# A change to a kernel

A Trainium2 kernel in raw Bass. Each change is traced through the code before it is run; then its result is given, and at the end why.

## The inputs

From the reference program:

~~~python
D_MODEL = 1024
BATCH = 1
SEQ = 512
DEPTH = 2
RET_HEADS = 4
RET_QK_DIM = 128
RET_V_DIM = 256
RET_QK_W = RET_HEADS * RET_QK_DIM
RET_V_W = RET_HEADS * RET_V_DIM
RET_CHUNK = 128
ROPE_BASE = 10000.0
POOL_WINDOWS = (2, 4, 8, 16)
POOL_GROUPS = 4
POOL_GROUP_DIM = D_MODEL // 8
POOL_W = POOL_GROUPS * POOL_GROUP_DIM
N_BRANCH = 2
IN_W = 2 * RET_QK_W + 2 * RET_V_W + POOL_W + N_BRANCH * D_MODEL
IN_SPLITS = (RET_QK_W, 2 * RET_QK_W, 2 * RET_QK_W + RET_V_W, 2 * RET_QK_W + 2 * RET_V_W,
             2 * RET_QK_W + 2 * RET_V_W + POOL_W, 2 * RET_QK_W + 2 * RET_V_W + POOL_W + D_MODEL)
N_EXPERTS = 16
N_GROUPS = 4
EXPERTS_PER_GROUP = N_EXPERTS // N_GROUPS
TOP_K = 2
D_EXPERT = D_MODEL // 2
MOE_BLOCK = 256
EPS = 1e-6
kernel_name = "hybrid_retention_pool_grouped_moe_adaln"
_drawn_inputs = setup_inputs
def setup_inputs(seed: int = 0) -> dict:
    key = jax.random.key(seed)
    ks = jax.random.split(key, 20)
    f32 = jnp.float32
    nrm = lambda k, shape, sc: jax.random.normal(k, shape, f32) * sc
    return {
        "x": nrm(ks[0], (BATCH, SEQ, D_MODEL), 1.0),
        "c": nrm(ks[1], (BATCH, D_MODEL), 1.0),
        "w_ada": nrm(ks[2], (DEPTH, D_MODEL, 6 * D_MODEL), 0.5 * D_MODEL ** -0.5),
        "b_ada": nrm(ks[3], (DEPTH, 6 * D_MODEL), 0.02),
        "norm1_g": 1.0 + nrm(ks[4], (DEPTH, D_MODEL), 0.02),
        "norm2_g": 1.0 + nrm(ks[5], (DEPTH, D_MODEL), 0.02),
        "w_in": nrm(ks[6], (DEPTH, D_MODEL, IN_W), D_MODEL ** -0.5),
        "w_ret_o": nrm(ks[7], (DEPTH, RET_V_W, D_MODEL), RET_V_W ** -0.5),
        "pool_w": nrm(ks[8], (DEPTH, POOL_GROUPS, POOL_GROUP_DIM, POOL_GROUP_DIM), POOL_GROUP_DIM ** -0.5),
        "pool_scale": 1.0 + nrm(ks[9], (DEPTH, POOL_W), 0.1),
        "w_pool_o": nrm(ks[10], (DEPTH, POOL_W, D_MODEL), POOL_W ** -0.5),
        "w_out": nrm(ks[11], (DEPTH, D_MODEL, D_MODEL), D_MODEL ** -0.5),
        "w_router": nrm(ks[12], (D_MODEL, N_EXPERTS), D_MODEL ** -0.5),
        "b_router": nrm(ks[13], (N_EXPERTS,), 0.01),
        "w_e_gate": nrm(ks[14], (DEPTH, N_EXPERTS, D_MODEL, D_EXPERT), D_MODEL ** -0.5),
        "w_e_up": nrm(ks[15], (DEPTH, N_EXPERTS, D_MODEL, D_EXPERT), D_MODEL ** -0.5),
        "w_e_down": nrm(ks[16], (DEPTH, N_EXPERTS, D_EXPERT, D_MODEL), D_EXPERT ** -0.5),
        "final_g": 1.0 + nrm(ks[17], (D_MODEL,), 0.02),
    }
def setup_inputs(seed=0):
    import zlib
    import numpy as np
    out = dict(_drawn_inputs(seed))
    spreads = {}
    factors = {}
    for name, (base, spread) in spreads.items():
        noise = np.random.default_rng([zlib.crc32(name.encode()), seed]).standard_normal(out[name].shape)
        drawn = base * np.exp(spread * noise) if base else spread * noise
        out[name] = __import__('jax').numpy.asarray(drawn.astype(out[name].dtype))
    for name, factor in factors.items():
        out[name] = (out[name] * factor).astype(out[name].dtype)
    return out
~~~

## The kernel

This version passes the check below. Parts that the changes do not touch are left out, as marked.

~~~python
from contextlib import ExitStack
import numpy as np
import concourse.bass as bass
from concourse import mybir
F32 = mybir.dt.float32
F32R = mybir.dt.float32r
I32 = mybir.dt.int32
ALU = mybir.AluOpType
ACT = mybir.ActivationFunctionType
AX = mybir.AxisListType.X
P = 128
D = 1024
T = 512
DEPTH = 2
NT = T // P
HEADS = 4
DK = 128
DV = 256
WINDOWS = (2, 4, 8, 16)
NE = 16
NG = 4
EPS = 1e-6
CAP = 128
# ... lines 24 to 38 left out
RAW_SLOTS = 8
W_SLOTS = 4
# ... lines 41 to 61 left out
STREAM = layer_stream()
RAW_OF_W = {s[1]: r for r, s in enumerate(STREAM) if s[0] == "w"}
# ... lines 64 to 91 left out
def constants():
# ... lines 93 to 101 left out
    put("iota", np.tile(i, (P, 1)))
    diag, diag0, off = np.zeros((P, 4, P)), np.zeros((P, 4, 16)), np.zeros((P, 4, 16))
    for g, w in enumerate(WINDOWS):
        a = np.zeros((2 * P, 2 * P))
        for s in range(2 * P):
            lo = max(s + 1 - w, 0)
# ... lines 108 to 128 left out
    both = np.stack([np.concatenate([cos, cos], 1), np.concatenate([-sin, sin], 1)])
    return np.ascontiguousarray(both.reshape(2, NT, P, DK).transpose(2, 0, 1, 3).astype(np.float32))
def build(nc, w, x_in, c_in, consts, rotary, ada_rows, pool_w, pool_scale, final_g, out):
# ... lines 132 to 134 left out
    y_rows = nc.dram_tensor("y_rows", (2 * T, D), F32, kind="Internal").ap()
    h_tiles = h_rows.rearrange("(j t p) d -> t p j d", j=2, t=NT)
    y_tiles = y_rows.rearrange("(j t p) d -> t p j d", j=2, t=NT)
    with ExitStack() as ctx:
        def sem(name):
            return ctx.enter_context(nc.semaphore(name))
        at = (nc.sbuf_base + 63) // 64 * 64
        def region(kib):
            nonlocal at
            at += int(kib * 1024)
            return at - int(kib * 1024)
        def sb(name, shape, dtype, offset):
            return nc.alloc_sbuf_tensor_at(name, shape, dtype, offset=offset)
        raw = sb("raw", [P, RAW_SLOTS, 1024], F32, region(32))
        w_hi = sb("w_hi", [P, W_SLOTS, 1024], F32R, region(16))
# ... lines 150 to 155 stand in the diff
        q_rot = sb("q_rot", [P, NT, 512], F32, A)
        k_rot = sb("k_rot", [P, NT, 512], F32, A + 8192)
        qT = sb("qT", [P, HEADS, T], F32, A + 16384)
        kT = sb("kT", [P, HEADS, T], F32, A + 24576)
        yT_hi = sb("yT_hi", [P, 8, T], F32R, A)
        yT_lo = sb("yT_lo", [P, 8, T], F32R, A + 16384)
        xgT_hi = sb("xgT_hi", [P, 2, D], F32R, A + 8192)
        xgT_lo = sb("xgT_lo", [P, 2, D], F32R, A + 16384)
# ... lines 164 to 170 stand in the diff
        first_part = sb("first_part", [P, 4, 512], F32, A + 20480)
        o_hot = sb("o_hot", [P, 8, P], F32, A)
        o_x = sb("o_x", [P, D], F32, A + 4096)
        o_xT = sb("o_xT", [P, 8, P], F32, A + 8192)
        o_w = sb("o_w", [P, 1024], F32, A + 12288)
        o_sig = sb("o_sig", [P, 2, 256], F32, A + 16384)
# ... lines 177 to 179 left out
        B = region(16)
# ... lines 181 to 183 left out
        y_out = sb("y_out", [P, 2, D], F32, B)
# ... lines 185 to 213 left out
        def small(name, n, dtype=F32):
            return sb(name, [P, n], dtype, region(((n * 4 + 63) // 64) * 64 / 1024))
        router_at = B + 8192
        def router_small(name, n, dtype=F32):
            nonlocal router_at
            router_at += (n * 4 + 63) // 64 * 64
            return sb(name, [P, n], dtype, router_at - (n * 4 + 63) // 64 * 64)
# ... lines 221 to 237 left out
        probs = router_small("probs", 64)
        s4 = router_small("s4", 16)
        s4b = router_small("s4b", 16)
        rt = router_small("rt", 128)
        pairs = router_small("pairs", 96)
        lg_parts = router_small("lg_parts", T)
# ... lines 244 to 249 stand in the diff
        pos = router_small("pos", 80)
        ovn = router_small("ovn", 16)
        ovc = router_small("ovc", 32)
        ovd = router_small("ovd", 32)
        slotf = small("slotf", 8)
        posk = router_small("posk", 8)
# ... lines 256 to 259 left out
        ov_base = small("ov_base", 1)
# ... lines 261 to 267 left out
        def k(name):
            o, n = CONST_AT[name]
            return const[:, o:o + n]
        ps = ctx.enter_context(nc.psum_tensor("ps", [P, 8, 512], F32))
        ident = k("ident")
# ... lines 273 to 281 left out
        unit_free = sem("unit_free")
# ... lines 283 to 312 left out
        x_final = sem("x_final")
# ... lines 314 to 324 left out
        row_stored = [sem(f"row_stored{i}") for i in range(2)]
# ... lines 326 to 348 left out
        hidT_hi_ready = sem("hidT_hi_ready")
        hidT_lo_ready = sem("hidT_lo_ready")
# ... lines 351 to 356 stand in the diff
        ov_y = sem("ov_y")
        norm_done = sem("norm_done")
# ... lines 359 to 365 left out
        def w_done(l, q):
            return l * PROD + (q + 1 + W_SLOTS)
        def acc_value(l, g, t):
            return l * (4 * NGROUP) + (4 * g + t + 1 + 4)
# ... lines 370 to 375 stand in the diff
        def _(sp):
            def load(piece, s, used):
                sp.wait_ge(raw_used, used)
                if piece in UNUSED:
                    sp.sem_inc(landed[s], 16)
                    return
                sp.dma_start(raw[:, s], w[bass.ds(piece, 1)].rearrange("o p n -> (o p) n")).then_inc(landed[s], 16)
            def first_load(piece):
                if piece >= RAW_SLOTS:
                    sp.wait_ge(first_used, piece - RAW_SLOTS + 1)
                sp.dma_start(raw[:, piece % RAW_SLOTS], w[bass.ds(piece, 1)].rearrange("o p n -> (o p) n")
# ... lines 387 to 392 stand in the diff
            for piece in (PRE, PRE + 1, *range(PRE - ADA_PIECES, PRE), PRE + 2, PRE + 3):
# ... lines 394 to 397 left out
                first_load(piece)
# ... lines 399 to 406 stand in the diff
                        sp.wait_ge(w_used, w_done(l, MIX - 1))
                    else:
                        sp.wait_ge(logits_ready, l + 1)
                    first = PRE + RAW_MIX + RAW_SLOTS + 4 * i
                    sp.dma_start(ahead[:, 4 * i:4 * i + 4], w[bass.ds(l * RAW + first, 4)].rearrange("o p n -> p o n")
                                 ).then_inc(ahead_landed[i], 16)
                for s in range(RAW_SLOTS):
                    first = PRE + RAW_MIX + RAW_SLOTS + AHEAD + s
# ... lines 415 to 420 stand in the diff
            sp.wait_ge(out_stored, 16 * NT)
        def overflow_blocks(eng, l):
            apart(eng)
            start = eng.value_load(ov_range[0:1, 0:1], min_val=0, max_val=DEPTH * NOV)
# ... lines 425 to 430 left out
        def _(act):
# ... lines 432 to 436 left out
            act.dma_start(first_bias[0:1], ada_rows[0:4, 0:512].unsqueeze(0)).then_inc(first_rows_landed, 16)
# ... lines 438 to 443 left out
            def hi(l, q, r):
                act.wait_ge(landed[r % RAW_SLOTS], land_value(l, r))
                act.wait_ge(w_used, l * PROD + (q + 1))
                act.activation(w_hi[:, q % W_SLOTS], raw[:, r % RAW_SLOTS], ACT.Copy).then_inc(w_hi_ready, 1)
            def row_deviations(t):
                act.activation(squares[:], x[:, t], ACT.Square, accum_out=x_ss[:, t:t + 1])
                act.drain()
                act.activation(x_std[:, t:t + 1], x_ss[:, t:t + 1], ACT.Sqrt, bias=k("eps"),
                               scale=1.0 / D).then_inc(x_std_ready, 1)
# ... lines 453 to 460 left out
            def full_deviation(t):
                act.activation(x_std[:, t:t + 1], x_ss[:, t:t + 1], ACT.Sqrt, bias=x_ms0[:, t:t + 1],
                               scale=1.0 / D).then_inc(x_std_ready, 1)
            def x_copy(l, t, halves=(0, 1)):
                for j in halves:
                    n = 2 * t + j
                    act.wait_ge(unit_ready, unit_value(l, "h2", n))
                    act.activation(hT[:, 4 * j:4 * j + 4, t * P:(t + 1) * P],
                                   ps[:, 4 + (UNIT0["h2"] + n) % 2].rearrange("p (a b) -> p a b", a=4),
                                   ACT.Copy).then_inc(unit_free, 1)
            def last_parts_copy(l):
                act.wait_ge(parts_ready, l * 2 + 2)
                act.activation(lg_parts[:, 3 * P:T], ps[:, 1, 0:P], ACT.Copy).then_inc(parts_copied, 1)
            def unit_hi_half(l, name, n, dst, scale=1.0):
                act.wait_ge(unit_ready, unit_value(l, name, n))
                bank = 4 + (UNIT0[name] + n) % 2
                act.activation(dst, ps[:, bank].rearrange("p (a b) -> p a b", a=4) if len(dst.shape) == 3 else ps[:, bank],
                               ACT.Copy, scale=scale).then_inc(unit_hi, 1)
# ... lines 479 to 481 left out
            def retention_head(l, h):
                for n in range(3):
                    i = 3 * h + n
                    act.wait_ge(kv_used, l * 12 + (i + 1 + 2))
                    act.activation(state[:, n], kv_sum[:, n], ACT.Copy, scale=GAMMA_C[h]).then_inc(state_ready, 1)
# ... lines 487 to 502 left out
            def read_group(l, g):
                name = NAMES[g]
                for t in range(NT):
                    if name == "k":
                        copy_rows(l, "k", t)
                    elif name in ("v0", "v1"):
                        half = int(name[1])
                        acc_wait(l, g, t)
                        for j in range(2):
                            h = 2 * half + j
                            last = act.activation(y[:, t, h * DV:(h + 1) * DV], ps[:, t, j * DV:(j + 1) * DV],
                                                  ACT.Copy, scale=k("vscale")[:, h:h + 1])
                        last.then_inc(acc_free, 1)
                    elif name == "u":
# ... lines 517 to 520 left out
                        act.activation(u[:, t], ps[:, t], ACT.Copy).then_inc(acc_free, 1)
# ... lines 522 to 528 left out
                    elif name in ("ar0", "ar1"):
                        acc_wait(l, g, t)
                        if name == "ar1":
                            act.wait_ge(merged_add, l * 8 + (t + 1))
# ... lines 533 to 538 stand in the diff
                    head_deviations(l, 1)
                elif name == "R1":
                    for b in range(4, 8):
                        merged_high(l, b)
            def copy_rows(l, name, t):
# ... lines 544 to 546 left out
                act.activation(dst, ps[:, t], ACT.Copy).then_inc(acc_free, 1)
            def merged_high(l, b):
                act.wait_ge(merged_add, l * 8 + (b + 1))
                act.activation(hT_hi[:, b], merged[:, b // 4, b % 4], ACT.Copy).then_inc(merged_hi, 1)
            def during(l, name, j):
                if name == "q":
                    copy_rows(l, "q", j)
                elif name in ("v0", "v1"):
                    which, dst = ("q", qT) if name == "v0" else ("k", kT)
                    act.wait_ge(unit_ready, unit_value(l, which, j))
                    act.activation(dst[:, :, j * P:(j + 1) * P],
                                   ps[:, 4 + (UNIT0[which] + j) % 2].rearrange("p (a b) -> p a b", a=HEADS),
                                   ACT.Copy).then_inc(unit_free, 1)
# ... lines 560 to 569 left out
            def expert(l, e):
                E = l * NE + e
                q0 = l * PROD + e * EXP
                odd = e % 2
                last = e == NE - 1
                def hi_e(n):
# ... lines 576 to 582 left out
                    act.activation(w_hi[:, n % W_SLOTS], expert_piece(e, n), ACT.Copy).then_inc(w_hi_ready, 1)
                def sig(half):
                    act.wait_ge(w_used, q0 + (MIX + 4 * half + 4 + W_SLOTS))
                    act.activation(tmp[:, half, 0:256], ps[:, half, 0:256], ACT.Silu).then_inc(act_sig, 1)
                def hidT(half):
                    act.wait_ge(hidT_ready, E * 2 + (half + 1))
                    act.activation(hidT_hi[:, 256 * half:256 * half + 256], ps[:, 6 + half, 0:256],
                                   ACT.Copy).then_inc(hidT_hi_ready, 1)
# ... lines 591 to 608 left out
            def gathered_hi(E, slot):
                for j in range(2):
                    act.wait_ge(xgT_ready, E * 2 + (j + 1 + 2))
                    act.activation(xgT_hi[:, slot, 512 * j:512 * j + 512], ps[:, 4 + j], ACT.Copy).then_inc(xgT_hi_ready, 1)
            def first_row_copy(a):
                act.wait_ge(first_sum, a + 1)
                dst = (shift_row, scale_row)[a // 2]
                act.activation(dst[:, 512 * (a % 2):512 * (a % 2) + 512], ps[:, 4 + a], ACT.Copy).then_inc(first_copied, 1)
# ... lines 617 to 636 left out
            for l in range(DEPTH):
                if l:
                    for t in range(NT):
                        act.wait_ge(x_final, l * NT + (t + 1))
# ... lines 641 to 670 left out
                for e in range(NE):
                    if e == NE - 1:
                        act.wait_ge(ov_count_ready, l + 1)
                        before, count = overflow_blocks(act, l)
                    expert(l, e)
                with act.If(count > 0):
                    apart(act)
                    with act.Fori(0, count) as slot:
                        b = slot + before
# ... lines 680 to 682 left out
                        one.then_inc(ov_step, 1)
                        act.wait_ge(ov_y, b * 16 + 16)
# ... lines 685 to 698 stand in the diff
        @block.vector
        def _(v):
            v.sem_inc(raw_used, PRE + RAW_SLOTS)
            v.sem_inc(y_copied, 1)
# ... lines 703 to 716 left out
            v.tensor_copy(cond_wide[:], cond[:].unsqueeze(2).broadcast_to([P, 8, 32])).then_inc(cond_ready, 1)
            def lo(l, q, r):
                v.wait_ge(w_hi_ready, l * PROD + (q + 1))
                v.tensor_tensor(w_lo[:, q % W_SLOTS], raw[:, r % RAW_SLOTS], w_hi[:, q % W_SLOTS],
                                ALU.subtract).then_inc(raw_used, 1)
            def ada_products(j, slot, acc):
                for i in range(2):
# ... lines 724 to 731 left out
                    last = v.drain()
# ... lines 733 to 754 left out
            def inverse_deviation(before, t):
                v.wait_ge(x_std_ready, before + (t + 1))
                v.reciprocal(x_rs[:, t:t + 1], x_std[:, t:t + 1])
                v.drain()
            def first_tile_half(half):
# ... lines 760 to 764 left out
                v.tensor_tensor(h_nat[:, 0, cols], h_nat[:, 0, cols], shift_row[:, cols],
                                ALU.add).then_inc(h_ready if half else h1_half, 1)
            def norm_tile(l, which, name, t):
                if t == 0 and (l or which):
                    v.wait_ge(norm_rows, l * 64 + 32 * which)
                if t >= 2 and which == 0:
                    v.wait_ge(unit_ready, unit_value(l, name, 2 * (t - 2) + 1))
                h = h2[t] if which else h_nat[:, t % 2]
                inverse_deviation(l * 8 + 4 * which, t)
                v.scalar_tensor_tensor(h[:, 0:D], x[:, t], x_rs[:, t:t + 1], scale_row[:], ALU.mult, ALU.mult)
                v.drain()
                v.tensor_tensor(h[:, 0:D], h[:, 0:D], shift_row[:], ALU.add).then_inc(h_ready, 1)
            def norm_lo(l, name, t):
                for j in range(2):
                    unit_lo_half(l, name, 2 * t + j, hT_hi, hT_lo, t, j)
# ... lines 780 to 790 left out
            def read_group(l, g):
                name = NAMES[g]
                for t in range(NT):
                    if name in ("g0", "g1"):
                        pair = int(name[1])
# ... lines 796 to 827 left out
            def retention_pair(l, h0):
# ... lines 829 to 846 left out
                def y_tiles(h, part, bank):
# ... lines 848 to 925 left out
            def ada_pieces(l, q):
                for a, j in ada_pieces_at(q):
# ... lines 928 to 933 left out
                    last = ada_products(j, r % RAW_SLOTS, a % 2)
                    if j == ADA_PIECES - 1:
                        last.then_inc(ada_mac, 1)
            def tt(dst, a, b, op):
                one = v.tensor_tensor(dst, a, b, op)
                v.drain()
                return one
# ... lines 941 to 946 left out
            def route_tokens(l):
# ... lines 948 to 970 left out
                v.tensor_tensor(lg3, lg3, wide(r1[:]), ALU.subtract).then_inc(max_off, 1)
# ... lines 972 to 990 left out
                v.tensor_tensor(chosen[:], hots[:, 0:64], hots[:, 64:128], ALU.add).then_inc(chosen_ready, 1)
# ... lines 992 to 1004 left out
                    one = v.tensor_scalar(hot0[:, t], k("iota"), pos[:, NE * t:NE * t + 1], chosen_f[:, NE * t:NE * t + 1],
                                          ALU.is_equal, ALU.mult)
                one.then_inc(hot0_ready, 1)
                v.tensor_tensor(h2[NT - 1][:], h2[NT - 1][:], shift_row[:], ALU.add).then_inc(h_ready, 1)
                both_chosen(posk, pos[:, 0:64])
                lo(l, MIX, RAW_MIX)
                for j in range(2):
# ... lines 1012 to 1017 stand in the diff
                gathered_lo(l * NE, 0, [1])
                for q in range(2, W_SLOTS):
# ... lines 1020 to 1025 stand in the diff
                for level in range(2, LEVELS):
                    v.scalar_tensor_tensor(ovn[:], pos[:, 64:80], float(level * CAP), ovn[:], ALU.is_gt, ALU.add)
                    v.drain()
                tt(ov_range_f[:, 0:1], ov_range_f[:, 0:1], ov_range_f[:, 1:2], ALU.add)
                v.tensor_reduce(ov_range_f[:, 1:2], ovn[:], AX, ALU.add)
# ... lines 1031 to 1066 left out
            def gathered_lo(E, slot, halves=(0, 1)):
                for j in halves:
                    v.wait_ge(xgT_hi_ready, E * 2 + (j + 1))
                    cols = slice(512 * j, 512 * j + 512)
                    v.tensor_tensor(xgT_lo[:, slot, cols], ps[:, 4 + j], xgT_hi[:, slot, cols],
                                    ALU.subtract).then_inc(xgT_lo_ready, 1)
            def expert(l, e):
                E = l * NE + e
                q0 = l * PROD + e * EXP
                odd = e % 2
                last = e == NE - 1
                def lo_e(n):
                    v.wait_ge(w_hi_ready, q0 + (MIX + n + 1))
                    v.tensor_tensor(w_lo[:, n % W_SLOTS], expert_piece(e, n), w_hi[:, n % W_SLOTS],
                                    ALU.subtract).then_inc(raw_used, 1)
                def hidden(half):
                    v.wait_ge(act_sig, E * 2 + (half + 1))
                    v.tensor_tensor(hid[:, 256 * half:256 * half + 256], tmp[:, half, 0:256], ps[:, half, 256:512],
                                    ALU.mult).then_inc(hid_ready, 1)
                def hidT(half):
                    v.wait_ge(hidT_hi_ready, E * 2 + (half + 1))
                    cols = slice(256 * half, 256 * half + 256)
                    v.tensor_tensor(hidT_lo[:, cols], ps[:, 6 + half, 0:256], hidT_hi[:, cols],
                                    ALU.subtract).then_inc(hidT_lo_ready, 1)
# ... lines 1091 to 1108 stand in the diff
                lo_e(8)
                lo_e(9)
# ... lines 1111 to 1114 left out
                if not last:
                    lo_e(12)
                    gathered_lo(E + 1, 1 - odd, [0])
                    lo_e(13)
                    gathered_lo(E + 1, 1 - odd, [1])
# ... lines 1120 to 1135 stand in the diff
                inverse_deviation(DEPTH * 8, t)
                v.scalar_tensor_tensor(x[:, t], x[:, t], x_rs[:, t:t + 1], scale_row[:], ALU.mult,
                                       ALU.mult).then_inc(norm_done, 1)
            for l in range(DEPTH):
                if l == 0:
# ... lines 1141 to 1151 left out
                    lo(0, 3, RAW_OF_W[3])
                    unit_lo_half(0, "h1", 1, hT_hi, hT_lo, 0, 1)
                    for t in range(1, NT):
                        norm_tile(0, 0, "h1", t)
                        norm_lo(0, "h1", t)
# ... lines 1157 to 1172 stand in the diff
                    ada_pieces(l, q)
                    if LAST[NAMES[g]] == q:
# ... lines 1175 to 1192 left out
                for e in range(NE):
                    if e == NE - 1:
                        before, count = overflow_blocks(v, l)
                    expert(l, e)
# ... lines 1197 to 1202 stand in the diff
                        for j in range(2):
                            for t in range(NT):
                                one = v.tensor_scalar(o_hot[:, 4 * j + t], k("iota"), ov_base[:, 0:1],
                                                      slotf[:, 4 * j + t:4 * j + t + 1], ALU.add, ALU.is_equal)
                        v.drain()
                        v.tensor_scalar(ov_base[:], ov_base[:], float(CAP), None, ALU.add).then_inc(ov_step, 1)
                        v.wait_ge(ov_step, b * OV_STEPS + 2)
                        v.tensor_scalar(o_idx_any[:], ps[:, 6, 0:1], -1.0, 0.0, ALU.add, ALU.max)
                        v.tensor_scalar(o_idx[:], ps[:, 6, 0:1], -1.0, None, ALU.add).then_inc(ov_step, 1)
# ... lines 1212 to 1222 left out
                        v.wait_ge(ov_step, b * OV_STEPS + 16)
                        v.tensor_copy(o_hidT[:], ps[:, 6].rearrange("p (a b) -> p a b", a=4)).then_inc(ov_step, 1)
# ... lines 1225 to 1241 stand in the diff
            pe.sem_inc(xgT_ready, 2)
            def three_passes(dst, a_hi, a_lo, b_hi, b_lo, start, stop):
# ... lines 1244 to 1246 left out
            def product(l, g, j, t):
# ... lines 1248 to 1251 left out
                if t == 0:
                    pe.wait_ge(raw_used, raw_value(l, RAW_OF_W[q]))
                if j == 0:
                    pe.wait_ge(acc_free, l * (4 * NGROUP) + (4 * g + t + 1))
                for i in range(2):
                    cols = slice(t * P, (t + 1) * P)
                    first, last = j == 0 and i == 0, j == n - 1 and i == 1
# ... lines 1259 to 1298 left out
            def group_tile(l, g, t):
                for j in range(GROUPS[g][1]):
                    if l == 0 and g == 0 and t == 0 and j == 1:
                        first_fold(3)
                    if l == 0 and g == 0 and t == 0 and j == 2:
                        norm_transposes_half(1)
                        pe.wait_ge(unit_free, unit_value(l, "h1", 1) + 2)
# ... lines 1306 to 1351 left out
            def retention_pair(l, h0):
# ... lines 1353 to 1365 left out
                def y_tiles(h, part, bank):
# ... lines 1367 to 1415 left out
            def first_rows_selected(l):
                pe.wait_ge(hot0_ready, l + 1)
                for t in range(NT):
                    pe.wait_ge(h_ready, l * 8 + (4 + t + 1))
                    for c in range(8):
                        j, i = divmod(c, 4)
                        one = pe.matmul(ps[:, 4 + j, i * P:(i + 1) * P], h2[t][:, c * P:(c + 1) * P], hot0[:, t],
# ... lines 1423 to 1428 stand in the diff
                    for t in range(NT):
# ... lines 1430 to 1440 left out
            def expert(l, e):
                E = l * NE + e
# ... lines 1443 to 1445 left out
                last = e == NE - 1
                def halves_ready(n):
                    pe.wait_ge(raw_used, r0 + (PRE + RAW_MIX + n + 1 + RAW_SLOTS))
                def gate_up(n):
                    half, j = n // 4, n % 4
                    halves_ready(n)
                    if j % 2 == 0:
                        pe.wait_ge(xgT_lo_ready, E * 2 + (j // 2 + 1))
# ... lines 1454 to 1459 left out
                def down(n):
                    j = n - 8
                    halves_ready(n)
                    if j == 0:
                        pe.wait_ge(y_copied, E + 1)
                    if j % 2 == 0:
                        pe.wait_ge(hidT_lo_ready, E * 2 + (j // 2 + 1))
# ... lines 1467 to 1474 left out
                def hidden_transposes(half):
                    pe.wait_ge(hid_ready, E * 2 + (half + 1))
# ... lines 1477 to 1519 left out
            for l in range(DEPTH):
                pe.wait_ge(y_copied, l * NE + 1)
                if l:
                    norm_transposes(l, 0)
                for t in range(NT):
                    pe.wait_ge(unit_free, unit_value(l, "h1", 2 * t + (1 if t or l else 0)) + 2)
                    group_tile(l, 0, t)
                for g in range(1, NGROUP - 1):
                    if NAMES[g] == "ap1":
                        pe.wait_ge(norm_pack_landed, l * 16 + 16)
                        pe.transpose(ps[:, 6, 96:112], norm_pack[:], ident[0:16, 0:16]).then_inc(norm_cols_ready, 1)
# ... lines 1531 to 1559 left out
                for e in range(NE):
                    if e == NE - 1:
                        pe.wait_ge(ov_count_ready, l + 1)
                        before, count = overflow_blocks(pe, l)
                    expert(l, e)
                with pe.If(count > 0):
                    pe.wait_ge(y_copied, l * NE + (NE + 1))
                    apart(pe)
                    with pe.Fori(0, count) as slot:
# ... lines 1569 to 1579 left out
                        for n in range(EXP):
# ... lines 1581 to 1587 left out
                            for i in range(2):
# ... lines 1589 to 1591 left out
                                                   start=n % 4 == 0 and i == 0, stop=n % 4 == 3 and i == 1)
                                else:
# ... lines 1594 to 1599 stand in the diff
            def add_load(a_all):
                src = ada_rows[bass.ds(4 + a_all, 1)].rearrange("o (a i n) -> (o i) a n", a=2, i=4)
# ... lines 1602 to 1613 left out
            def expert(l, e):
                E = l * NE + e
# ... lines 1616 to 1622 stand in the diff
            for l in range(DEPTH):
                pool.wait_ge(x_final, l * NT + NT)
                apart(pool)
# ... lines 1626 to 1652 left out
                for half in range(2):
                    pool.wait_ge(merged_ready, l * 8 + (4 * half + 4))
                    apart(pool)
                    pool.dma_start(x[:, 2 * half:2 * half + 2].rearrange("p t d -> p (t d)"),
                                   x_state[:, half * 2 * D:(half + 1) * 2 * D]).then_inc(x_back[half], 16)
                for t in range(NT):
                    pool.wait_ge(h_ready, l * 8 + (4 + t + 1))
                    apart(pool)
                    pool.dma_start(h_tiles[t], h2[t][:].unsqueeze(1).broadcast_to([P, 2, D])).then_inc(row_stored[t % 2], 16)
# ... lines 1662 to 1664 left out
                apart(pool)
                broadcast_rows(gate_row, l * NADA + 6, gate_landed)
                if l < DEPTH - 1:
# ... lines 1668 to 1674 stand in the diff
                for e in range(1, XG_SLOTS):
                    gather(l, e)
                for e in range(NE):
                    if e == NE - 1:
                        pool.wait_ge(ov_count_ready, l + 1)
                        before, count = overflow_blocks(pool, l)
# ... lines 1681 to 1687 stand in the diff
                        pool.wait_ge(ov_step, b * OV_STEPS + 3)
                        e = pool.value_load(ov_expert[0:1, bass.ds(slot, 1)], min_val=0, max_val=NE - 1)
                        apart(pool)
                        pool.indirect_dma_start(o_x[:], None, h_rows, bass.IndirectOffsetOnAxis(ap=o_idx_any[:, 0:1], axis=0)
                                                ).then_inc(ov_x, 16)
                        for n in range(EXP):
                            pool.wait_ge(ov_step, b * OV_STEPS + (5 + n if n < 8 else 17 + n - 8))
                            apart(pool)
                            pool.dma_start(o_w[:], w[bass.ds(l * RAW + e * EXP + (PRE + RAW_MIX + n), 1)].rearrange("o p n -> (o p) n")
                                           ).then_inc(ov_w, 16)
                        pool.wait_ge(ov_step, b * OV_STEPS + OV_STEPS)
                        apart(pool)
# ... lines 1700 to 1705 stand in the diff
            pool.dma_start(scale_row[:], final_g.broadcast_to([P, D])).then_inc(norm_rows, 16)
# ... lines 1707 to 1784 left out
~~~

## The check

Each version is built for the chip and then run in the instruction-level simulator with its race detector on. The run must end, and the outputs must be finite and agree with the reference within bounds. A version can fail by a data race, a semaphore race, a deadlock, NaN or inf, wrong values, a read of memory that it has not written, or a refusal by the build. The simulator fills memory that was never written with NaN and refuses most reads of bytes that still belong to an earlier tile.

## Change 1, to the kernel above

~~~diff
--- before.py
+++ after.py
@@ -150,6 +150,7 @@
         w_lo = sb("w_lo", [P, W_SLOTS, 1024], F32R, region(16))
         hT_hi = sb("hT_hi", [P, 8, T], F32R, region(16))
         hT_lo = sb("hT_lo", [P, 8, T], F32R, region(16))
+        hT_at = at - 32 * 1024
         hT = sb("hT", [P, 8, T], F32, at - 32 * 1024)
         ahead = sb("ahead", [P, AHEAD, 1024], F32, at - 32 * 1024)
         A = region(32)
@@ -164,7 +165,11 @@
         hid = sb("hid", [P, 512], F32, A + 24576)
         hidT_hi = sb("hidT_hi", [P, 512], F32R, A + 26624)
         hidT_lo = sb("hidT_lo", [P, 512], F32R, A + 28672)
-        y_pair = sb("y_pair", [P, NT, 2, D], F32, A)
+        pair_early = sb("pair_early", [P, 2, 2, D], F32, hT_at)
+        pair_2 = sb("pair_2", [P, 2, D], F32, A)
+        pair_3 = [sb(f"pair_3{j}", [P, D], F32, A + 8192 + 8192 * j) for j in range(2)]
+        hot_last = sb("hot_last", [P, NT, P], F32, A + 30720)
+        slot_last = sb("slot_last", [P, NT, P], F32, A + 24576)
         cond_wide = sb("cond_wide", [P, 8, 32], F32, A)
         first_bias = sb("first_bias", [P, 4, 512], F32, A + 4096)
         first_gain = sb("first_gain", [P, 2, 512], F32, A + 12288)
@@ -244,6 +249,12 @@
         r1 = router_small("r1", 4)
         top = router_small("top", 8)
         wts = small("wts", 8)
+        w_early = small("w_early", 8)
+        w_block = small("w_block", 8)
+        in_block = small("in_block", 8)
+        w_last = router_small("w_last", 4)
+        w_slots = router_small("w_slots", 8)
+        w_both = router_small("w_both", 8)
         hots = router_small("hots", 128)
         chosen = router_small("chosen", 64, F32R)
         chosen_f = router_small("chosen_f", 64)
@@ -351,6 +362,13 @@
         y_copied = sem("y_copied")
         ov_count_ready = sem("ov_count_ready")
         pair_in = [sem(f"pair_in{i}") for i in range(NT)]
+        y_filled = sem("y_filled")
+        hot_last_ready = sem("hot_last_ready")
+        hot_last_turned = sem("hot_last_turned")
+        slot_last_ready = sem("slot_last_ready")
+        z_half = sem("z_half")
+        last_added = sem("last_added")
+        ov_pair = sem("ov_pair")
         ov_step = sem("ov_step")
         ov_w = sem("ov_w")
         ov_x = sem("ov_x")
@@ -370,6 +388,13 @@
         def unit_value(l, name, n):
             return l * NUNIT + (UNIT0[name] + n + 1)
         OV_STEPS = 22
+        STORED = (32 + 16 * (NE // 2), 32 + 16 * (NE // 2 - 1))
+        PAIR_DMAS = (16, 16, 16, 32)
+        ADD_BANK = (0, 4, 6, 2)
+        def pair(t, j):
+            if t < 2:
+                return pair_early[:, t, j]
+            return pair_2[:, j] if t == 2 else pair_3[j][:]
         def apart(eng):
             eng.sem_inc(steps, 1)
         @block.sync
@@ -387,6 +412,14 @@
                              ).then_inc(landed[piece % RAW_SLOTS], 16)
             def x_load(t):
                 sp.dma_start(x[:, t], x_in[:, t * D:(t + 1) * D]).then_inc(x_landed[t], 16)
+            def pairs_load(l):
+                for p in range(2):
+                    sp.wait_ge(row_stored[p], (l + 1) * STORED[p])
+                for t in range(2):
+                    sp.dma_start(pair_early[:, t], y_tiles[t]).then_inc(pair_in[t], 16)
+                sp.dma_start(pair_2[:], y_tiles[2]).then_inc(pair_in[2], 16)
+                for j in range(2):
+                    sp.dma_start(pair_3[j][:], y_tiles[3][:, j]).then_inc(pair_in[3], 16)
             for piece in range(PRE - ADA_PIECES):
                 first_load(piece)
             x_load(0)
@@ -399,8 +432,7 @@
             for l in range(DEPTH):
                 for r in range(0 if l else RAW_SLOTS, RAW_MIX + RAW_SLOTS):
                     if l and r == W_SLOTS:
-                        for t in range(NT):
-                            sp.wait_ge(pair_in[t], l * 16)
+                        pairs_load(l - 1)
                     load(l * RAW + PRE + r, r % RAW_SLOTS, l * RAW + PRE + r + 1)
                 for i in (1, 0):
                     if i:
@@ -415,6 +447,7 @@
                     load(l * RAW + first, s, l * RAW + (first + 1 - AHEAD))
                 for r in range(RAW_MIX + AHEAD + 2 * RAW_SLOTS, RAW):
                     load(l * RAW + PRE + r, r % RAW_SLOTS, l * RAW + PRE + r + 1)
+            pairs_load(DEPTH - 1)
             for t in range(NT):
                 sp.wait_ge(norm_done, t + 1)
                 sp.dma_start(out[t * P:(t + 1) * P], x[:, t]).then_inc(out_stored, 16)
@@ -533,6 +566,10 @@
                         act.activation(sig_ret[:, t], ps[:, t], ACT.Sigmoid).then_inc(acc_free, 1)
             def misc(l, name):
                 if name == "u":
+                    if l == 0:
+                        for t in range(NT):
+                            act.dma_start(y_tiles[t], x_in[:, t * D:(t + 1) * D].unsqueeze(1).broadcast_to([P, 2, D])
+                                          ).then_inc(y_filled, 16)
                     retention_pair(l, 0)
                     retention_pair(l, 2)
                     head_deviations(l, 0)
@@ -685,14 +722,12 @@
                 act.nop()
                 act.activation(spare[:], k("eps"), ACT.Sqrt)
                 if l < DEPTH - 1:
-                    for q in range(W_SLOTS):
+                    for q in range(W_SLOTS - 1):
                         hi(l + 1, q, RAW_OF_W[q])
-                for p in range(2):
-                    act.wait_ge(row_stored[p], l * 160 + 160)
-                apart(act)
-                for t in range(NT):
-                    act.dma_start(y_pair[:, t], y_tiles[t]).then_inc(pair_in[t], 16)
-                apart(act)
+                act.wait_ge(hot_last_turned, l + 1)
+                act.activation(slot_last[:], ps[:, 4].rearrange("p (a b) -> p a b", a=NT), ACT.Copy).then_inc(slot_last_ready, 1)
+                if l < DEPTH - 1:
+                    hi(l + 1, W_SLOTS - 1, RAW_OF_W[W_SLOTS - 1])
             for t in range(NT):
                 act.wait_ge(x_final, DEPTH * NT + (t + 1))
                 row_deviations(t)
@@ -1012,6 +1047,7 @@
                     for t in range(NT):
                         one = v.tensor_scalar(hot[:, j, t], k("iota"), posk[:, 4 * j + t:4 * j + t + 1], None, ALU.is_equal)
                 one.then_inc(hot_ready, 1)
+                pair_weights()
                 gathered_lo(l * NE, 0, [0])
                 lo(l, MIX + 1, RAW_MIX + 1)
                 overflow_count()
@@ -1020,6 +1056,20 @@
                     lo(l, MIX + q, RAW_MIX + q)
                 v.wait_ge(idx_sum, l + 1)
                 v.tensor_scalar(idx[:], ps[:, 6, 496:512], -1.0, None, ALU.add).then_inc(idx_ready, 1)
+            def pair_weights():
+                v.tensor_scalar(w_slots[:], posk[:], float(CAP), None, ALU.is_lt)
+                v.drain()
+                tt(w_slots[:], w_slots[:], wts[:], ALU.mult)
+                tt(w_both[:].unsqueeze(2), w_slots[:].unsqueeze(2),
+                   hots[:].rearrange("p (s e) -> p s e", e=NE)[:, :, NE - 1:NE], ALU.mult)
+                v.tensor_tensor(w_early[:], w_slots[:], w_both[:], ALU.subtract)
+                tt(w_last[:], w_both[:, 0:4], w_both[:, 4:8], ALU.add)
+            def last_hot(l):
+                for t in range(NT):
+                    at_last = NE * t + NE - 1
+                    one = v.tensor_scalar(hot_last[:, t], k("iota"), pos[:, at_last:at_last + 1], w_last[:, t:t + 1],
+                                          ALU.is_equal, ALU.mult)
+                one.then_inc(hot_last_ready, 1)
             def overflow_count():
                 v.tensor_scalar(ovn[:], pos[:, 64:80], float(CAP), None, ALU.is_gt)
                 v.drain()
@@ -1091,18 +1141,23 @@
                 def rows_out(before, half):
                     if half == 0:
                         v.wait_ge(w_used, l * PROD + (MIX + EXP * before + EXP + W_SLOTS))
-                        v.wait_ge(row_stored[before % 2], l * 160 + (before // 2) * 16 + 32)
+                        v.wait_ge(row_stored[before % 2], l * STORED[before % 2] + (before // 2) * 16 + 32)
                     cols = slice(512 * half, 512 * half + 512)
                     one = v.tensor_tensor(y_out[:, before % 2, cols], ps[:, 2 + half], gate_row[:, cols], ALU.mult)
                     if half == 1:
                         one.then_inc(y_copied, 1)
+                    elif before == NE - 1:
+                        one.then_inc(z_half, 1)
                 lo_e(4)
+                if last:
+                    rows_out(e - 1, 0)
+                    rows_out(e - 1, 1)
                 lo_e(5)
-                if e:
+                if e and not last:
                     rows_out(e - 1, 0)
                 hidden(0)
                 lo_e(6)
-                if e:
+                if e and not last:
                     rows_out(e - 1, 1)
                 lo_e(7)
                 hidT(0)
@@ -1120,16 +1175,22 @@
                     lo_e(14)
                     lo_e(15)
                 if last:
+                    last_hot(l)
+                    for t in range(2):
+                        combine(l, t)
                     rows_out(e, 0)
                     rows_out(e, 1)
+            def weighted_pair(t, weights, parts=(0, 1)):
+                for j in parts:
+                    v.scalar_tensor_tensor(x[:, t], pair(t, j), weights[:, 4 * j + t:4 * j + t + 1], x[:, t], ALU.mult, ALU.add)
+                    v.drain()
             def combine(l, t, parts=(0, 1)):
-                if 0 in parts:
-                    v.wait_ge(pair_in[t], l * 16 + 16)
-                    v.scalar_tensor_tensor(x[:, t], y_pair[:, t, 0], wts[:, t:t + 1], x[:, t], ALU.mult, ALU.add)
-                    v.drain()
-                if 1 in parts:
-                    v.scalar_tensor_tensor(x[:, t], y_pair[:, t, 1], wts[:, 4 + t:5 + t], x[:, t], ALU.mult,
-                                           ALU.add).then_inc(x_final, 1)
+                v.wait_ge(pair_in[t], (l + 1) * PAIR_DMAS[t])
+                weighted_pair(t, w_early, parts)
+            def last_add(l, t):
+                v.wait_ge(last_added, l * NT + (t + 1))
+                v.tensor_tensor(x[:, t].rearrange("p (h n) -> p h n", h=2), ps[:, ADD_BANK[t]:ADD_BANK[t] + 2],
+                                x[:, t].rearrange("p (h n) -> p h n", h=2), ALU.add).then_inc(x_final, 1)
             def normed_output(t):
                 if t == 0:
                     v.wait_ge(norm_rows, DEPTH * 64 - 16)
@@ -1157,16 +1218,24 @@
                     v.drain()
                     v.sem_inc(x_final, NT)
                 else:
-                    combine(l - 1, 0)
-                    combine(l - 1, 1, (0,))
+                    lo(l, 0, RAW_OF_W[0])
+                    last_add(l - 1, 0)
+                    lo(l, 1, RAW_OF_W[1])
                     norm_tile(l, 0, "h1", 0)
-                    combine(l - 1, 1, (1,))
+                    last_add(l - 1, 1)
+                    lo(l, 2, RAW_OF_W[2])
+                    lo(l, 3, RAW_OF_W[3])
                     norm_lo(l, "h1", 0)
-                    for t in range(1, NT):
-                        norm_tile(l, 0, "h1", t)
-                        if t + 1 < NT:
-                            combine(l - 1, t + 1)
-                        norm_lo(l, "h1", t)
+                    combine(l - 1, 2)
+                    norm_tile(l, 0, "h1", 1)
+                    last_add(l - 1, 2)
+                    norm_lo(l, "h1", 1)
+                    combine(l - 1, 3)
+                    norm_tile(l, 0, "h1", 2)
+                    last_add(l - 1, 3)
+                    norm_lo(l, "h1", 2)
+                    norm_tile(l, 0, "h1", 3)
+                    norm_lo(l, "h1", 3)
                 for q in range(LAST["O0"] + 1):
                     g, j = piece_at(q)
                     during(l, NAMES[g], j)
@@ -1197,6 +1266,8 @@
                 with v.If(count > 0):
                     overflow_tables(l)
                     v.wait_ge(w_used, l * PROD + (PROD + W_SLOTS))
+                    for t in range(2, NT):
+                        v.wait_ge(pair_in[t], (l + 1) * PAIR_DMAS[t])
                     apart(v)
                     with v.Fori(0, count) as slot:
                         b = slot + before
@@ -1225,17 +1296,27 @@
                         v.wait_ge(ov_step, b * OV_STEPS + 21)
                         v.tensor_tensor(o_y[:, 0:512], ps[:, 2], gate_row[:, 0:512], ALU.mult)
                         v.tensor_tensor(o_y[:, 512:1024], ps[:, 3], gate_row[:, 512:1024], ALU.mult).then_inc(ov_step, 1)
-                        v.wait_ge(ov_y, b * 16 + 16)
+                        v.wait_ge(ov_pair, b * 80 + 80)
+                        v.tensor_scalar(w_block[:], slotf[:], ov_base[:, 0:1], None, ALU.is_lt)
+                        v.tensor_scalar(in_block[:], slotf[:], float(CAP), ov_base[:, 0:1], ALU.add, ALU.is_ge)
+                        v.drain()
+                        tt(w_block[:], w_block[:], in_block[:], ALU.mult)
+                        tt(w_block[:], w_block[:], wts[:], ALU.mult)
+                        for t in range(NT):
+                            weighted_pair(t, w_block)
                 v.nop()
-                if l < DEPTH - 1:
-                    for q in range(W_SLOTS):
-                        lo(l + 1, q, RAW_OF_W[q])
-                v.nop()
-            for t in range(NT + 1):
-                if t < NT:
-                    combine(DEPTH - 1, t)
-                if t:
-                    normed_output(t - 1)
+            last = DEPTH - 1
+            combine(last, 2)
+            last_add(last, 0)
+            last_add(last, 1)
+            combine(last, 3, (0,))
+            normed_output(0)
+            combine(last, 3, (1,))
+            last_add(last, 2)
+            normed_output(1)
+            last_add(last, 3)
+            normed_output(2)
+            normed_output(3)
         @block.tensor
         def _(pe):
             pe.sem_inc(w_used, W_SLOTS)
@@ -1423,6 +1504,20 @@
                                         start=t == 0 and i == 0, stop=t == NT - 1, skip_group_check=True)
                         if t == NT - 1 and i == 3:
                             one.then_inc(xgT_ready, 1)
+            def last_rows_added(l):
+                pe.wait_ge(hot_last_ready, l + 1)
+                for t in range(NT):
+                    one = pe.transpose(ps[:, 4, t * P:(t + 1) * P], hot_last[:, t], ident)
+                one.then_inc(hot_last_turned, 1)
+                pe.wait_ge(slot_last_ready, l + 1)
+                pe.wait_ge(z_half, l + 1)
+                for t in range(NT):
+                    for half in range(2):
+                        if t == 0 and half == 1:
+                            pe.wait_ge(y_copied, l * NE + (NE + 1))
+                        one = pe.matmul(ps[:, ADD_BANK[t] + half], slot_last[:, t], y_out[:, (NE - 1) % 2, 512 * half:512 * half + 512],
+                                        start=True, stop=True)
+                    one.then_inc(last_added, 1)
             def row_ids(l):
                 pe.wait_ge(hot_ready, l + 1)
                 for j in range(2):
@@ -1594,6 +1689,7 @@
                                     mm = pe.matmul(ps[:, 2 + i], o_hidT[:, n - 8], piece, start=n == 8, stop=n == 11)
                             mm.then_inc(ov_step, 1)
                 pe.nop()
+                last_rows_added(l)
         @block.gpsimd
         def _(pool):
             pool.dma_start(const[:], consts).then_inc(consts_landed, 16)
@@ -1616,7 +1712,11 @@
                 if e + XG_SLOTS < NE:
                     pool.wait_ge(xgT_ready, E * 2 + 4)
                     gather(l, e + XG_SLOTS)
+                if e == NE - 1:
+                    return
                 pool.wait_ge(y_copied, E + 2)
+                if E == 0:
+                    pool.wait_ge(y_filled, 16 * NT)
                 pool.indirect_dma_start(y_rows, bass.IndirectOffsetOnAxis(ap=idx[:, e:e + 1], axis=0), y_out[:, e % 2], None,
                                         bounds_check=2 * T - 1, oob_is_err=False).then_inc(row_stored[e % 2], 16)
             pool.wait_ge(ada_add_clear, 1)
@@ -1668,7 +1768,7 @@
                     broadcast_rows(shift_row, l * NADA + 8, norm_rows)
                     broadcast_rows(scale_row, l * NADA + 10, norm_rows)
                 for p in range(2):
-                    pool.wait_ge(row_stored[p], l * 160 + 32)
+                    pool.wait_ge(row_stored[p], l * STORED[p] + 32)
                 pool.wait_ge(idx_ready, l + 1)
                 pool.wait_ge(xgT_ready, l * NE * 2 + 4)
                 apart(pool)
@@ -1681,7 +1781,7 @@
                     expert(l, e)
                 with pool.If(count > 0):
                     for p in range(2):
-                        pool.wait_ge(row_stored[p], l * 160 + 160)
+                        pool.wait_ge(row_stored[p], (l + 1) * STORED[p])
                     apart(pool)
                     with pool.Fori(0, count) as slot:
                         b = slot + before
@@ -1700,6 +1800,13 @@
                         pool.indirect_dma_start(y_rows, bass.IndirectOffsetOnAxis(ap=o_idx[:, 0:1], axis=0), o_y[:], None,
                                                 bounds_check=2 * T - 1, oob_is_err=False).then_inc(ov_y, 16)
                         pool.wait_ge(ov_y, b * 16 + 16)
+                        apart(pool)
+                        for t in range(2):
+                            pool.dma_start(pair_early[:, t], y_tiles[t]).then_inc(ov_pair, 16)
+                        pool.dma_start(pair_2[:], y_tiles[2]).then_inc(ov_pair, 16)
+                        for j in range(2):
+                            pool.dma_start(pair_3[j][:], y_tiles[3][:, j]).then_inc(ov_pair, 16)
+                        pool.wait_ge(ov_pair, b * 80 + 80)
                 apart(pool)
                 pool.nop()
             pool.wait_ge(norm_rows, DEPTH * 64 - 32)
~~~

### Trace

1. Hunks in order.
- Buffers: `y_pair` goes; `pair_early` (16 KiB at `hT_at`), `pair_2` (A), `pair_3[j]` (A+8192, A+16384), `hot_last` (A+30720) and `slot_last` (A+24576) come. Nine short weight rows and seven semaphores are added.
- Constants: `STORED` = (160, 144), `PAIR_DMAS` = (16, 16, 16, 32), `ADD_BANK` = (0, 4, 6, 2).
- SP: `pairs_load` replaces the `pair_in` waits and also runs at the end.
- ACT: fills `y_rows` in layer 0, copies bank 4 to `slot_last`, delays `hi` of q=3, drops its pair loads.
- Vector: `pair_weights`, `last_hot`, `z_half`, earlier `rows_out(14)`, a new `combine`, `last_add`, a reordered layer start, and overflow weighting.
- PE: `last_rows_added`, using bank 4 and the `ADD_BANK` banks.
- Pool: expert 15 no longer stores, new `row_stored` values, and pair reloads per overflow block.

2. Counts of `row_stored`. Each layer adds 32 per parity through `h_tiles`. Even experts 0..14 add 8·16, giving 160; odd experts 1..13 add 7·16, giving 144. `rows_out(15)` in layer 0 waits for 7·16+32 = 144, which is expert 13's store. `rows_out(14)` waits for 144, expert 12's. Layer 1 starts from 160 and 144. The counts agree.

3. Does SP hang in `pairs_load(0)`? It stands after loads r=0..3 of layer 1, which need `lo_e(4)`..`lo_e(7)` of expert 15. It needs the store of expert 14, so `y_copied` of 16, which `rows_out(14,1)` gives right after `lo_e(4)`. Pieces 8..11 of expert 15 were loaded earlier in the ring. `combine(l,0)` then finds `pair_in[0]` at 16. It does not hang.

4. Overlays. `pair_3[0]` covers xgT_hi slot 0 and `pair_3[1]` covers xgT_lo slot 0; expert 15 uses slot 1. Expert 14's use of slot 0 ended before the `w_used` wait in `rows_out(14,0)`. `hot_last` spans A+30720..32768, past `hidT_lo`. `slot_last` covers `hid`, whose last PE read precedes `hot_last_turned`. `pair_early` covers `hT_hi`, first rewritten in layer 1 after tile 0 is normalised, and both early combines precede that on Vector. `pair_2` covers `q_rot`; ACT passes its four `x_final` waits first, and `x_final` 4 follows `combine(l-1,3)`. These places are ordered.

5. Is `y_rows` read unwritten? ACT fills all four tiles ([P,2,D] from `x_in`), Pool waits for `y_filled` 64 before the first scatter, and SP waits for `row_stored`. Rows of expert 15 hold old finite data with weight zero in `w_early`. Closed by `pool.wait_ge(y_filled, 16 * NT)`.

6. The new matmul. `hot_last[:, t]` is [token, slot]; transposed it is [slot, token], and with `y_out[:, 1]` as the moving operand the result is [token, 512], one bank. Weights appear once, since `w_both` is subtracted from `w_early`. All operands are fp32 in SBUF and outputs are in PSUM. `last_add` takes one PSUM tensor and one SBUF tensor, which the Trainium skill's page "PSUM — Partial Sum Buffer" allows.

7. Overflow. Vector waits for `pair_in` 2 and 3 before `o_hot` overwrites A. Five DMAs of 16 give `ov_pair` b·80+80. `w_block` tests ov_base−128 ≤ slotf < ov_base after the increment, the same tokens as `o_hot`. The reloaded pairs still hold the early rows for the later `combine`. PE's later writes to banks 2 and 3 are held by `slot_last_ready`, which ACT gives only after its `ov_y` wait, and `ov_y` follows Vector's reads. Ordered.

8. PE's writes in `last_rows_added`. The transposes put `hot_last` in bank 4; ACT reads it and increments `slot_last_ready`; PE waits. t=0 goes to banks 0,1, t=1 to 4,5, t=2 to 6,7, t=3 to 2,3. `z_half` and `y_copied` (l·16+17) protect banks 2,3 and `y_out`. Fine on the write side.

9. Who holds these banks until `last_add` has read them? Vector in layer 1 runs `last_add(0,0)` (banks 0,1), `lo`, `norm_tile(1,0,"h1",0)`, then `last_add(0,1)` (banks 4,5). `norm_tile` ends with `.then_inc(h_ready, 1)`, before the read of banks 4,5. PE after `last_rows_added(0)` runs `pe.wait_ge(y_copied, l * NE + 1)`, with 17 met, and then `norm_transposes(l, 0)`.

10. Where do those transposes write? Every unit uses `bank = 4 + (UNIT0[name] + n) % 2`, so h1 units 0 and 1 fill banks 4 and 5, which are tile 1's sums. Does `unit_free` hold PE? Its increments come from readers of earlier units, all long done, and `last_add` increments only `x_final`. The body of `norm_transposes` is left out. On the printed lines the signal it needs for tile 0 is `h_ready`, and no semaphore between `last_add(l-1, 1)` and PE's transposes is printed. Vector's read of ps[:, 4:6] is therefore concurrent with PE's write of the same banks.

11. Can program order save it? Vector issues `last_add(0,1)` right after the `h_ready` increment and reads 1024 columns; PE is released by that same increment. The same skill page says a TensorE write and a VectorE access on one bank and quadrant at once raise a collision, so nothing serialises them in hardware either.

12. The other tiles. t=0 is read before `norm_tile` 0. Bank 0 is next written by group 0 tile 0, after that tile's units are free. t=2 in banks 6,7 has no early writer. t=3 in banks 2,3 is read before `norm_lo(l,"h1",2)`, which PE needs before writing bank 2. `h_nat[:,1]` or anything over `y_out` written at t=1 follows `norm_lo` 0 or `norm_hi` 0, hence PE's last matmul. Only tile 1 is exposed.

13. Weighing. Space, counts, overflow and deadlock close. The exposed place is banks 4,5 at the start of layer 1, on every schedule unordered, with or without overflow. The race detector should report it before wrong values could be compared; only a wait in the omitted `norm_transposes` would prevent it.

Verdict before the run: it fails with a data race (chance of passing: 12 in 100).

### Result

The version failed with a data race.

~~~text
PsumBankConflict: PSUM bank conflict (core 0): PE WRITE(ps) and the earlier DVE READ(ps) both use PSUM bank 4, partitions 0-31, and nothing orders them: the earlier instruction is DVE instruction #778 and engine PE is only synchronized with DVE instructions through #777.
Prior Instruction I-5929 : DVE TensorTensor wait:S[last_added]>=2 out=[dt.float32@x_91_set+1024:[[4096, 128], [1, 1024]]] in=[dt.float32@ps_set+2048:[[4096, 128], [1, 1024]], dt.float32@x_91_set+1024:[[4096, 128], [1, 1024]]] op=AluOpType.add  update:S[x_final]++1
Current Instruction I-11738 :  PE Matmult wait:S[unit_free]>=41 out=[dt.float32@ps_set+2048:[[4096, 128], [1, 128]]] in=[dt.float32@const_118_set:[[1516, 128], [1, 128]], dt.float32@h_nat_100_set:[[2048, 128], [1, 128]]] start_tensor_calc=True stop_tensor_calc=True is_transpose=True tile_size=(128, 128) tile_position=(0, 0) 
~~~

## Trying a fix

Steps 9 to 11 found this fault: DVE #778 is `last_add(0, 1)` reading banks 4 and 5. The PE transpose that waits for `unit_free` at 41 writes bank 4, ordered only through #777. Moving the read before `norm_tile` puts it before the `h_ready` increment that releases PE.

~~~diff
--- before.py
+++ after.py
@@ -1222,6 +1222,6 @@
                     last_add(l - 1, 0)
                     lo(l, 1, RAW_OF_W[1])
+                    last_add(l - 1, 1)
                     norm_tile(l, 0, "h1", 0)
-                    last_add(l - 1, 1)
                     lo(l, 2, RAW_OF_W[2])
                     lo(l, 3, RAW_OF_W[3])
~~~

`last_add(l - 1, 1)` then finishes before the drains inside `norm_tile`, so the `h_ready` increment also covers its reads of banks 4 and 5. It needs only `last_added` at 2, which PE reaches without Vector's layer 1 work, so no deadlock should follow; `x_final` still counts tiles in order. The main risk is a second race over the other add banks or the overlays, which this first report could have hidden. Chance of passing: 80 in 100.

The patched version passed the check.

The run confirms that the read of banks 4 and 5 now precedes PE's transposes; no chip ran it. That `h_ready` releases PE rests on the left-out body of `norm_transposes`, though the message and the pass agree with it. The patch cures the fault and keeps the whole change: tile 1's add now comes before tile 0's normalisation on Vector, and so before PE's transposes. A PE wait on `x_final` before `norm_transposes(l, 0)` would be another place.

## Why change 1 failed

The rule comes from the message: accesses by two engines to one PSUM bank and the same partitions must be ordered. Before the change, `combine` read `y_pair` in SBUF, so no sums waited in the banks of the `h1` transposes and this order was not needed.

A chip could meet the fault too: the page "PSUM — Partial Sum Buffer" says overlapping TensorE and VectorE accesses can give wrong data, and a later read could find transposes in place of sums. Not run.

The trace in hindsight. The forecast before the run was right, with the right cause. Steps 9 to 11 decided it.

False: step 1, "Nine short weight rows": the diff adds six (`w_early`, `w_block`, `in_block`, `w_last`, `w_slots`, `w_both`). False: step 4, "`x_final` 4 follows `combine(l-1,3)`": the semaphore reaches 4 at the start of layer 0, and the value that follows `combine(0, 3)` is 8.

Steps 10 and 13 left open a wait in the omitted `norm_transposes`; the message shows no protection from one. Step 12's words on `h_nat` and `y_out` rest on left-out lines. The trace named no second fault, and the patched version showed none.

To carry over. When a change leaves results in PSUM banks that another phase reuses, check that the last read of each bank is ordered before the next engine's write to it. A wait of the writer does this only if the increment that meets it comes after that read, whichever semaphore carries it.
